# A change to a kernel

A Trainium2 kernel in raw Bass. Each change is traced through the code before it is run; then its result is given, and at the end why.

## The inputs

From the reference program:

~~~python
D_MODEL = 1024
BATCH = 1
SEQ = 1024
DEPTH = 1
DEC_BATCH = 8
DEC_SEQ = 1
PAST_LEN = 2048
PAGE_SIZE = 128
N_HEADS = 8
KV_HEADS = 2
HEADS_PER_GROUP = N_HEADS // KV_HEADS
HEAD_DIM = 64
Q_DIM = N_HEADS * HEAD_DIM
KV_DIM = KV_HEADS * HEAD_DIM
CMP_LEN = 32
CMP_STRIDE = 16
CMP_HID = 2 * HEAD_DIM
SEL_LEN = 64
N_SEL_BLOCKS = 16
WINDOW = 512
Q_BLOCK = 128
GM_GROUPS = 4
GM_CHUNK = 128
GM_DIM = D_MODEL // 2
GM_GROUP_DIM = GM_DIM // GM_GROUPS
D_FF = -(-8 * D_MODEL // (3 * 256)) * 256
PLE_DIM = 256
N_BUCKETS = 32
MAX_DISTANCE = 128
EPS = 1e-6
NEG_INF = -1e30
FORCE_SCORE = 1e6
IN_DIM = Q_DIM + 6 * KV_DIM + 3 * N_HEADS + 2 * GM_DIM + 2 * D_MODEL
kernel_name = 'nsa_gmlp_parallel_hybrid_step'
~~~

The reference program's inputs, by name, type and shape:

~~~text
x_prompt: float32 [1, 1024, 1024]
x_sample: float32 [8, 1, 1024]
cache_cmp_kv: float32 [1, 160, 128, 2, 2, 64]
cache_slc_kv: float32 [1, 160, 128, 2, 2, 64]
state_win_kv: float32 [1, 8, 512, 2, 2, 64]
page_table: int32 [8, 16]
p_prompt: float32 [1, 1, 1024, 256]
p_sample: float32 [1, 8, 1, 256]
rel_bias: float32 [32, 8]
ln_mix_pre: float32 [1, 1024]
w_in: float32 [1, 1024, 4376]
cmp_pe_k: float32 [1, 32, 64]
cmp_w1_k: float32 [1, 2048, 128]
cmp_w2_k: float32 [1, 128, 64]
cmp_pe_v: float32 [1, 32, 64]
cmp_w1_v: float32 [1, 2048, 128]
cmp_w2_v: float32 [1, 128, 64]
gm_ln_g: float32 [1, 512]
gm_ln_b: float32 [1, 512]
gm_ws: float32 [1, 4, 128, 128]
gm_bs: float32 [1, 4, 128]
w_branch_nsa: float32 [1, 512, 1024]
w_branch_gm: float32 [1, 512, 1024]
w_out: float32 [1, 1024, 1024]
ln_mix_post: float32 [1, 1024]
ln_ffn_pre: float32 [1, 1024]
w_ffn_gate: float32 [1, 1024, 2816]
w_ffn_up: float32 [1, 1024, 2816]
w_ffn_down: float32 [1, 2816, 1024]
ln_ffn_post: float32 [1, 1024]
w_ple: float32 [1, 256, 1024]
w_ple_gate: float32 [1, 1024, 1024]
ln_ple_post: float32 [1, 1024]
~~~

## The kernel

This version passes the check below. Parts that the changes do not touch are left out, as marked.

~~~python
from contextlib import ExitStack
import concourse.bass as bass
from concourse import mybir
F32 = mybir.dt.float32
F32R = mybir.dt.float32r
I32 = mybir.dt.int32
ALU = mybir.AluOpType
ACT = mybir.ActivationFunctionType
AX = mybir.AxisListType.X
P = 128
D = 1024
T = 1024
B = 8
N = T + B
NT = 3
NW = N // NT
DC = D // P
TT = T // P
FFN_PARTS = (6, 6, 5, 5)
FP = max(FFN_PARTS)
# ... lines 21 to 25 left out
NSEL = 33
# ... lines 27 to 35 left out
def tokens(ap):
    return ap.rearrange("p (n w) -> p n w", n=NT)
def chunks(ap, n):
    return ap.rearrange("p (c t) -> p c t", c=n)
class Core:
    pass
class Stage:
    def __init__(self, k, name):
        self.k, self.name, self.stack, self.mine = k, name, ExitStack(), []
# ... lines 45 to 47 left out
    def sems(self, names):
        new = [self.k.nc.alloc_semaphore(f"{self.name}_{n}") for n in names.split()]
        self.mine += new
        return new
# ... lines 52 to 58 left out
def build(nc, g, out, scratch, kept):
    with ExitStack() as ctx:
# ... lines 61 to 65 left out
        sizes = {"X": DC * N, "H": DC * N, "Z": 21360, "W": 2048, "CW": 4096}
        sb("slab", [P, sum(sizes.values()) + 8])
# ... lines 68 to 73 left out
        k.X = place("X", "X", [P, DC, N])
        k.HL = place("HL", "X", [P, DC, N], F32R)
# ... lines 76 to 80 left out
        k.XL = place("XL", "Z", [P, DC, N], F32R)
        k.W = place("W", "W", [P, 2, DC, P])
        k.CW = place("CW", "CW", [P, 4096])
        k.WS = place("WS", "CW", [P, 2, 2, DC, P], F32R)
        k.E = sb("E", [P, 5632])
        k.R1 = sb("R1", [P, N])
        k.ident = sb("ident", [P, P])
        k.ones = sb("ones", [P, P])
        k.gains = sb("gains", [P, 5, DC])
        k.gtok = sb("gtok", [P, TT, 24])
        k.gfm = sb("gfm", [24, B])
        k.pid = sb("pid", [P, B], I32)
        k.relb = sb("relb", [33, H])
        k.tiny = sb("tiny", [P, 16])
        k.kvtok = k.Z[:, 0:9 * KV].rearrange("p (t f) -> p t f", f=KV)
        o = 9 * KV
        k.Q = chunks(k.Z[:, o:o + 4 * N], 4)
        k.KT3 = chunks(k.Z[:, o + 3 * N:o + 6 * N], 3)
        o += 4 * N
        k.KT = chunks(k.Z[:, o:o + 2 * N], 2)
        o += 2 * N
        k.OG = chunks(k.Z[:, o:o + 4 * N], 4)
        o += 4 * N
        k.ON = chunks(k.Z[:, o:o + 4 * N], 4)
        k.ONr = k.Z[:, o:o + 4 * N]
        k.MT = chunks(k.Z[:, 0:8 * N], 8)
# ... lines 107 to 112 stand in the diff
        k.KC = k.E[:, 0:9 * P].rearrange("p (b n) -> p b n", b=9)
        k.VC = k.E[:, 9 * P:18 * P].rearrange("p (b n) -> p b n", b=9)
        k.QS8 = k.Hr[:, 8192:8256].rearrange("p (b h) -> p b h", b=B)
        k.OC = k.E[:, 5176:5240].rearrange("p (b h) -> p b h", b=B)
        k.BB = k.ON[:, 0:2, 0:704]
        k.S = samples(k.ONr[:, 2 * N:2 * N + 704])
        k.unit = k.ONr[:, 704:832]
        k.GT = k.ONr[:, 832:960]
        k.cmp_past = [k.ONr[:, 0:4096], k.Hr[:, 0:4096]]
        k.w1 = k.CW[:].rearrange("p (kv c m) -> p kv c m", kv=2, c=16)
        k.cmp_gathered = [ctx.enter_context(nc.semaphore(f"cmp_gathered_{i}")) for i in range(2)]
        k.w1_in = ctx.enter_context(nc.semaphore("w1_in"))
        k.kv_stored = ctx.enter_context(nc.semaphore("kv_stored"))
        xr = k.X[:].rearrange("p c t -> p (c t)")
        k.past = [x[:, 4096 * i:4096 * (i + 1)] for x in (xr, k.Hr) for i in range(2)]
        k.gathered = [ctx.enter_context(nc.semaphore(f"gathered_{i}")) for i in range(4)]
        k.NB = k.E[:, 2304:4352].rearrange("p (h j) -> p h j", h=H)
        k.BC = k.E[:, 4352:5304].rearrange("p (h m) -> p h m", h=H)
        k.WM = k.E[:, 5304:5432]
        k.used = []
        load_x(k)
        norm_stage(k, "norm1", k.X, spill=True)
        project_kv(k)
        project_quv(k)
        spatial_gate(k)
        compress(k)
        forget_semaphores(k)
        select_blocks(k)
        sample_attention(k)
        bias_tables(k)
        prompt_attention(k)
# ... lines 144 to 155 stand in the diff
    with Stage(k, "load") as st:
        xtok = k.Z[:, 0:9 * D].rearrange("p (t f) -> p t f", f=D)
        ps = st.psum("ps", [P, 4, 1024])
        x_in = st.sems(" ".join(f"x_in_{t}" for t in range(9)))
        eye_in, const_in, ones_set, transposed, copied, rel_in, rel_sub, pid_in, pid_mul = st.sems(
            "eye_in const_in ones_set transposed copied rel_in rel_sub pid_in pid_mul")
        pid1 = st.stack.enter_context(nc.sbuf_tensor("pid1", [P, B + 1], I32))
        far = st.stack.enter_context(nc.sbuf_tensor("far", [32, H], F32))
        block = st.block()
        @block.sync
        def _(sp):
            sp.dma_start(k.ident[:], g["eye"]).then_inc(eye_in, 16)
            for t in range(TT):
                sp.dma_start(xtok[:, t, :], g["x_prompt"][t * P:(t + 1) * P, :]).then_inc(x_in[t], 16)
            sp.dma_start(xtok[0:B, TT, :], g["x_sample"]).then_inc(x_in[TT], 16)
            for i, n in enumerate(("ln_mix_pre", "ln_mix_post", "ln_ffn_pre", "ln_ffn_post", "ln_ple_post")):
                sp.dma_start(k.gains[:, i, :], g[n].rearrange("a (c p) -> p (a c)", p=P),
                             allow_slow_non_contiguous=True).then_inc(const_in, 16)
            sp.wait_ge(const_in, 5 * 16)
        @block.scalar
        def _(act):
            act.dma_start(k.relb[0:32, :], g["rel_bias"]).then_inc(rel_in, 16)
            act.dma_start(far[:], g["rel_bias"][31:32, :].to_broadcast([32, H])).then_inc(rel_in, 16)
            for i in range(16):
                act.dma_start(pid1[8 * i:8 * i + 8, 0:B],
                              g["page_table"][:, i:i + 1].rearrange("b i -> i b").to_broadcast([8, B]),
# ... lines 182 to 184 left out
        def _(pool):
# ... lines 186 to 188 left out
            nc.gpsimd.tensor_tensor(k.pid[:], pid1[:, 0:B], pid1[:, B:B + 1].to_broadcast([P, B]),
                                    ALU.add).then_inc(pid_mul, 1)
            pool.wait_ge(pid_mul, 2)
        @block.tensor
        def _(pe):
            pe.wait_ge(eye_in, 16)
            for t in range(9):
                m = P if t < TT else B
                pe.wait_ge(x_in[t], 16)
                if t >= 4:
                    pe.wait_ge(copied, t - 3)
                for c in range(DC):
                    last = nc.tensor.transpose(ps[:, t % 4, c * P:c * P + m], xtok[0:m, t, c * P:(c + 1) * P],
                                               k.ident[0:m, 0:m])
                last.then_inc(transposed, 1)
        @block.vector
        def _(dve):
            nc.vector.memset(k.ones[:], 1.0 / D).then_inc(ones_set, 1)
            nc.vector.memset(k.relb[32:33, :], NEG).then_inc(ones_set, 1)
            for t in range(9):
                m = P if t < TT else B
                dve.wait_ge(transposed, t + 1)
                nc.vector.tensor_copy(k.X[:, :, t * P:t * P + m],
                                      ps[:, t % 4].rearrange("p (c t) -> p c t", c=DC)[:, :, 0:m]).then_inc(copied, 1)
            dve.wait_ge(rel_in, 32)
            nc.vector.tensor_tensor(k.relb[0:32, :], k.relb[0:32, :], far[:], ALU.subtract).then_inc(rel_sub, 1)
            dve.wait_ge(rel_sub, 1)
            dve.wait_ge(ones_set, 2)
            dve.wait_ge(copied, 9)
def forget_semaphores(k):
# ... lines 219 to 232 stand in the diff
        def adds_before(c, pool):
            return sum((x in on_pool) == pool for x in range(c + 1))
        block = st.block()
        @block.sync
        def _(sp):
            if spill:
                sp.dma_start(k.kept, k.X[:].rearrange("p c t -> p (c t)")).then_inc(spilled, 16)
# ... lines 240 to 246 stand in the diff
            act.wait_ge(inverse, 2)
# ... lines 248 to 260 stand in the diff
                else:
                    dve.wait_ge(summed, c)
                    nc.vector.tensor_tensor(ssq, ssq, sq[:, c % 2, :], ALU.add).then_inc(summed, 1)
            dve.wait_ge(mean, 1)
            nc.vector.tensor_scalar(tokens(rstd), ps[:, :, 0:NW], EPS, None, ALU.add).then_inc(inverse, 1)
            dve.wait_ge(inverse, 1)
            nc.vector.reciprocal(rstd, rstd).then_inc(inverse, 1)
            dve.wait_ge(root, 1)
            if residual is None:
                return
            gain = k.gains[:, residual, :]
            def add(c):
                dve.wait_ge(scaled, c + 1)
                nc.vector.tensor_tensor(k.X[:, c, :], onto[:, c, :], ring[:, c % 4, :], ALU.add).then_inc(added, 1)
            for c in range(DC):
                if c >= 4:
                    if c - 4 in on_pool:
                        dve.wait_ge(added_pool, adds_before(c - 4, True))
                    else:
                        dve.wait_ge(added, adds_before(c - 4, False))
                nc.vector.scalar_tensor_tensor(out=ring[:, c % 4, :], in0=src[:, c, :], scalar=gain[:, c:c + 1],
                                               in1=rstd, op0=ALU.mult, op1=ALU.mult).then_inc(scaled, 1)
                if c and c - 1 not in on_pool:
                    add(c - 1)
            add(DC - 1)
            dve.wait_ge(added, DC - len(on_pool))
        @block.gpsimd
        def _(pool):
            if residual is not None:
                for n, c in enumerate(on_pool):
                    pool.wait_ge(scaled, c + 1)
                    nc.gpsimd.tensor_tensor(k.X[:, c, :], onto[:, c, :], ring[:, c % 4, :], ALU.add).then_inc(added_pool, 1)
                pool.wait_ge(added_pool, len(on_pool))
class NormSplit:
    def __init__(self, k, st, gain, rstd):
        self.k, self.gain, self.rstd = k, gain, rstd
        self.scaled, self.hi_done, self.lo_done = st.sems("h_scaled h_hi h_lo")
        self.ring = chunks(k.E[:, 2 * N:5 * N], 3)
    def vector(self, dve):
        k, nc = self.k, self.k.nc
        def scale(c):
            if c >= 3:
                dve.wait_ge(self.lo_done, c - 2)
            nc.vector.scalar_tensor_tensor(out=self.ring[:, c % 3, :], in0=k.X[:, c, :], scalar=k.gains[:, self.gain, c:c + 1],
# ... lines 305 to 319 left out
def gemm_tile(k, acc, s, src, nk):
    for c in range(nk):
        for n in range(NT):
            last = k.nc.tensor.matmul(acc[:, s, n, 0:NW], k.W[:, s, c, :], src[:, c, n * NW:(n + 1) * NW],
                                      start=(c == 0), stop=(c == nk - 1))
    return last
def split_tile(k, acc, s, ws, hi, lo, nk, first=0, more=False, wait=None):
    for c in range(first, nk):
        if wait is not None:
            wait[0].wait_ge(wait[1], c + 1)
        for part, src in ((0, hi), (0, lo), (1, hi)):
            for n in range(NT):
                last = k.nc.tensor.matmul(acc[:, s, n, 0:NW], k.WS[:, ws, part, c, :], src[:, c, n * NW:(n + 1) * NW],
                                          start=(c == 0 and part == 0 and src is hi), stop=(c == nk - 1 and part == 1 and not more))
# ... lines 334 to 340 left out
def project_kv(k):
    nc, g, out, w = k.nc, k.g, k.out, k.g["w_in"]
    with Stage(k, "kv") as st:
        acc = st.psum("acc", [P, 2, NT, 512])
        tp = st.psum("tp", [P, 2, 512])
        mm_done, acc_free, evacuated, tr_done, tp_free, samples_copied, hi_done, split_done, slot_ok = st.sems(
            "mm_done acc_free evacuated tr_done tp_free samples_copied hi_done split_done slot_ok")
        tmp = chunks(k.E[:, 0:2 * N], 2)
# ... lines 349 to 382 left out
        def _(pe):
            pe.sem_inc(mm_done, 2)
            pe.sem_inc(tr_done, 6)
            with pe.Fori(0, 3) as i:
                for s in range(2):
                    pe.wait_ge(split_done, 2 * i + s + 3)
                    pe.wait_ge(acc_free, 2 * i + s + 1)
# ... lines 390 to 394 left out
            pe.wait_ge(acc_free, 7)
# ... lines 396 to 411 left out
        def _(act):
            act.sem_inc(acc_free, 2)
            h.scalar(act)
            with act.Fori(0, 3) as i:
                for s in range(2):
                    act.wait_ge(mm_done, 2 * i + s + 3)
                    act.wait_ge(tr_done, 6 * i + 3 * s + 3)
                    nc.scalar.activation(tokens(tmp[:, s, :]), acc[:, s, :, 0:NW], ACT.Copy).then_inc(evacuated, 1)
                    if s == 0:
                        nc.scalar.activation(tokens(k.KT3[:, i, :]), acc[:, s, :, 0:NW], ACT.Copy).then_inc(acc_free, 1)
                    else:
                        act.wait_ge(evacuated, 2 * i + s + 1)
                        act.sem_inc(acc_free, 1)
            act.wait_ge(mm_done, 9)
            act.wait_ge(tr_done, 6 + 15)
            nc.scalar.activation(tokens(tmp[0:24, 0, :]), acc[0:24, 0, :, 0:NW], ACT.Sigmoid).then_inc(evacuated, 1)
# ... lines 428 to 449 left out
def project_quv(k):
    nc, w = k.nc, k.g["w_in"]
    with Stage(k, "quv") as st:
        acc = st.psum("acc", [P, 2, NT, 512])
        tp = st.psum("tp", [P, 2, 512])
        mm_done, acc_free, tr_done, tp_free, hi_done, split_done, slot_ok = st.sems(
            "mm_done acc_free tr_done tp_free hi_done split_done slot_ok")
        tmp = chunks(k.ONr[:, 0:2 * N], 2)
# ... lines 458 to 476 left out
        def _(pe):
            pe.sem_inc(mm_done, 2)
            pe.sem_inc(tr_done, 6)
            with pe.Fori(0, 2) as i:
                for s in range(2):
                    pe.wait_ge(split_done, 2 * i + s + 3)
                    pe.wait_ge(acc_free, 2 * i + s + 1)
                    split_tile(k, acc, s, s, k.HH, k.HL, DC).then_inc(mm_done, 1)
            with pe.Fori(0, 2) as i:
                for s in range(2):
                    pe.wait_ge(split_done, 2 * i + s + 7)
                    pe.wait_ge(acc_free, 2 * i + s + 5)
                    split_tile(k, acc, s, s, k.HH, k.HL, DC).then_inc(mm_done, 1)
            with pe.Fori(0, 2) as i:
                for s in range(2):
                    pe.wait_ge(split_done, 2 * i + s + 11)
                    pe.wait_ge(acc_free, 2 * i + s + 9)
                    split_tile(k, acc, s, s, k.HH, k.HL, DC).then_inc(mm_done, 1)
                for s in range(2):
                    pe.wait_ge(acc_free, 2 * i + s + 2 + 8 + 1)
# ... lines 497 to 517 left out
        def _(act):
            act.sem_inc(acc_free, 2)
            with act.Fori(0, 2) as i:
                for s in range(2):
                    act.wait_ge(mm_done, 2 * i + s + 3)
                    nc.scalar.activation(tokens(k.Q[:, 2 * i + s, :]), acc[:, s, :, 0:NW], ACT.Copy,
                                         scale=HD ** -0.5).then_inc(acc_free, 1)
            with act.Fori(0, 2) as i:
                for s in range(2):
                    act.wait_ge(mm_done, 2 * i + s + 7)
                    nc.scalar.activation(tokens(k.OG[:, 2 * i + s, :]), acc[:, s, :, 0:NW],
                                         ACT.Gelu_apprx_tanh).then_inc(acc_free, 1)
            with act.Fori(0, 2) as i:
                for s in range(2):
                    act.wait_ge(mm_done, 2 * i + s + 11)
                    act.wait_ge(tr_done, 6 * i + 3 * s + 3)
                    nc.scalar.activation(tokens(tmp[:, s, :]), acc[:, s, :, 0:NW],
                                         ACT.Gelu_apprx_tanh).then_inc(acc_free, 1)
# ... lines 536 to 549 left out
def spatial_gate(k):
    nc, g, out = k.nc, k.g, k.out
    NG = 4
    with Stage(k, "gm") as st:
# ... lines 554 to 556 left out
        const_in, w_turned, w_masked, stats, norm, v_ready, mixed, biased, mixed_free, smp_t, smp, stores = st.sems(
# ... lines 558 to 612 left out
        def _(dve):
# ... lines 614 to 623 left out
            nc.vector.tensor_scalar(rs, mv[:, :, 1], EPS, None, ALU.add).then_inc(norm, 1)
# ... lines 625 to 640 left out
            for a, b, m in ((0, TT, P), (TT, 9, B)):
                v = k.vtok[0:m, a:b, :]
                last = nc.vector.tensor_tensor(v, v, bb[0:m, :].unsqueeze(1).to_broadcast([m, b - a, GM]), ALU.add)
                last.then_inc(stats if a == 0 else v_ready, 1)
            dve.wait_ge(stats, 31)
            for q in range(NG):
                dve.wait_ge(mixed, q + 1)
                nc.vector.tensor_tensor(mix[:, q % 2, :].rearrange("p (c t) -> p c t", c=TT),
                                        ps[:, q % 2].rearrange("p (c t) -> p c t", c=TT),
                                        bs[:, q, :].unsqueeze(1).to_broadcast([P, TT, P]), ALU.add).then_inc(mixed_free, 1)
# ... lines 651 to 653 left out
            for q in range(NG):
                nc.vector.tensor_scalar(vs[:, q, :], sp_[:, q * B:(q + 1) * B], w00[:, q:q + 1], bs[:, q, 0:1],
                                        ALU.mult, ALU.add).then_inc(smp, 1)
# ... lines 657 to 663 left out
def compress(k):
    nc, g = k.nc, k.g
    with Stage(k, "cmp") as st:
# ... lines 667 to 670 left out
        prompt_in, regrouped_k, regrouped_v, w_in, w2_cleared, w2_placed, pe_done, pe_copied, tr_done, tp_copied, pre_done, silu_done, kv_done, kv_copied = st.sems(
            "prompt_in regrouped_k regrouped_v w_in w2_cleared w2_placed pe_done pe_copied tr_done tp_copied pre_done silu_done kv_done kv_copied")
        G = [x.rearrange("p (r f) -> p r f", r=16) for x in k.cmp_past]
        RG = [k.W[:].rearrange("p a c m -> p (a c m)")[:, 0:2048], k.E[:, 3584:5632]]
        TR = k.Hr[:, 4096:8192].rearrange("p (kv c g n) -> p kv c g n", kv=2, c=8, g=2)
        w1 = k.w1
        sh = k.E[:, 2304:2816].rearrange("p (kv g n) -> p kv g n", kv=2, g=2)
        w2k = k.E[:, 2816:3072].rearrange("p (g m) -> p g m", g=2)
        w2v = k.E[:, 3072:3136]
        pos = k.E[:, 3136:3168].rearrange("p (kv c) -> p kv c", kv=2)
# ... lines 681 to 808 left out
def select_blocks(k):
    nc, g = k.nc, k.g
    R = B * H
    with Stage(k, "sel") as st:
        ps = st.psum("ps", [P, 8, 512])
        cleared, q_placed, const_in, scored, negated, exped, inverted, scaled, turned, turned_out, imp1, imp1_out, imp, imp_out, placed, out_c, ranked, row, widened, mask_turned, mask_out, bias_out, tables, cleared_self, oc_out, lg, qf = st.sems(
            "cleared q_placed const_in scored negated exped inverted scaled turned turned_out imp1 imp1_out imp imp_out placed "
# ... lines 816 to 832 left out
        SC = room(36, R)[:, 0:NSEL]
        before = room(NSEL * NSEL, R)
# ... lines 835 to 843 left out
        sq = "p (j i) -> p j i"
# ... lines 845 to 890 left out
        def _(dve):
            nc.vector.memset(QS, 0.0).then_inc(cleared, 1)
            nc.vector.memset(k.QS8, 0.0).then_inc(cleared, 1)
            nc.vector.tensor_copy(relb64.rearrange("p (b h) -> p b h", b=B), k.relb[:].unsqueeze(1).to_broadcast([33, B, H])).then_inc(lg, 1)
            dve.wait_ge(cleared, 2)
# ... lines 896 to 912 left out
            for i in range(2):
# ... lines 914 to 916 left out
                for x in (16, 21):
                    nc.vector.tensor_tensor(bb[0:B, :, x, :], own[:, 32 * i:32 * i + 32].rearrange("p (b h) -> p b h", h=H),
                                            ps[0:B, 2, 160:168].unsqueeze(1).to_broadcast([B, 4, H]), ALU.add).then_inc(tables, 1)
# ... lines 920 to 938 left out
            one = SC.unsqueeze(1).to_broadcast([R, NSEL, NSEL])
            other = SC.unsqueeze(2).to_broadcast([R, NSEL, NSEL])
            nc.vector.tensor_tensor(C1.rearrange(sq, j=NSEL), one, other, ALU.is_gt).then_inc(ranked, 1)
            nc.vector.tensor_tensor(C2.rearrange(sq, j=NSEL), one, other, ALU.is_equal).then_inc(ranked, 1)
# ... lines 943 to 945 left out
            nc.vector.tensor_tensor(C1, C1, C2, ALU.add).then_inc(ranked, 1)
            dve.wait_ge(ranked, 4)
            nc.vector.tensor_reduce(cnt, C1.rearrange(sq, j=NSEL), AX, ALU.add).then_inc(ranked, 1)
# ... lines 949 to 958 left out
            for i in range(2):
                nc.vector.tensor_tensor(samples(k.BB[:, i, :])[:, :, 0:16, :],
                                        ps[:, 2, 0:128].rearrange("p (r h) -> p r h", h=H).unsqueeze(1).to_broadcast([P, 4, 16, H]),
                                        MASK[:, 32 * i:32 * i + 32].rearrange("p (b h) -> p b h", h=H).unsqueeze(2)
                                        .to_broadcast([P, 4, 16, H]), ALU.add).then_inc(tables, 1)
# ... lines 964 to 972 left out
def sample_attention(k):
    nc, g = k.nc, k.g
    with Stage(k, "smp") as st:
# ... lines 976 to 979 left out
        win_in = st.sems(" ".join(f"win_in_{j}" for j in range(4)))
        tr_done, copied_even, copied_odd, scored, added, maxed, max_turned, max_out, diag, max_spread, centred, exped, summed, sum_spread, inverted, factor, p_ready, pv_done, o_cleared, o_copied, o_turned, o_done, turn_now = st.sems(
            "tr_done copied_even copied_odd scored added maxed max_turned max_out diag max_spread centred exped summed sum_spread "
            "inverted factor p_ready pv_done o_cleared o_copied o_turned o_done turn_now")
        copied = (copied_even, copied_odd)
        G = [x.rearrange("p (r f) -> p r f", r=16) for x in k.past]
        GW = k.CW[:].rearrange("p (j r f) -> p j r f", j=4, r=4)
        kT = k.E[:, 2304:2304 + 2048].rearrange("p (u n) -> p u n", u=4)
# ... lines 988 to 990 left out
        M1, dg, L1, F = (k.ONr[:, o + 64 * i:o + 64 * (i + 1)] for i in range(4))
# ... lines 992 to 1023 left out
        def _(pe):
            with pe.Fori(0, 2) as i:
                for u in range(20):
# ... lines 1027 to 1033 left out
                    for x in range(4):
                        src = G[j][:, 4 * q + x, 0:P] if q < 4 else GW[:, j, x, 0:P]
                        last = nc.tensor.transpose(tp[:, u % 4, x * P:(x + 1) * P], src, k.ident[:])
# ... lines 1037 to 1048 left out
                pe.wait_ge(summed, 2 * i + 2)
# ... lines 1050 to 1074 left out
        def _(dve):
# ... lines 1076 to 1078 left out
            with dve.Fori(0, 2) as i:
                def add(pair):
                    dve.wait_ge(scored, 4 * i + 2 * pair + 2)
                    x = k.S[:, 2 * pair:2 * pair + 2]
                    y = sc[:, pair, 0:352].rearrange("p (b c h) -> p b c h", b=2, h=H)
                    z = k.BB[:, bass.ds(i, 1), pair * 352:(pair + 1) * 352].rearrange("p a (b c h) -> p (a b) c h", b=2, h=H)
                    for c0, c1, m in ((0, 16, P), (17, 21, P), (16, 17, B), (21, 22, B)):
                        nc.vector.tensor_tensor(x[0:m, :, c0:c1, :], y[0:m, :, c0:c1, :], z[0:m, :, c0:c1, :], ALU.add).then_inc(added, 1)
                for u in range(1, 20, 2):
                    dve.wait_ge(tr_done, 20 * i + u + 1)
                    nc.vector.tensor_copy(kT[:, u % 4, :], tp[:, u % 4, :]).then_inc(copied_odd, 1)
                    if u == 13:
                        add(0)
                add(1)
# ... lines 1093 to 1105 left out
                for r, (c0, c1) in enumerate(parts):
                    nc.vector.tensor_reduce(L1.rearrange(by_branch, r=2, b=4)[:, r], pb[:, :, c0:c1, :].rearrange("p b c h -> p b h c"),
                                            AX, ALU.add).then_inc(summed, 1)
                dve.wait_ge(sum_spread, i + 1)
                nc.vector.reciprocal(F, misc[:, 64:128]).then_inc(inverted, 1)
                dve.wait_ge(inverted, i + 1)
                gates = k.GT.rearrange("p (r x) -> p r x", r=2)[:, :, bass.ds(32 * i, 32)]
                nc.vector.tensor_tensor(F.rearrange("p (r x) -> p r x", r=2), F.rearrange("p (r x) -> p r x", r=2), gates,
                                        ALU.mult).then_inc(factor, 1)
                dve.wait_ge(factor, i + 1)
                for r, (c0, c1) in enumerate(parts):
                    f = F[:, 32 * r:32 * r + 32].rearrange("p (b h) -> p b h", b=4).unsqueeze(2).to_broadcast([P, 4, c1 - c0, H])
# ... lines 1118 to 1123 left out
                for gr in range(2):
                    h0 = slice(gr * HD, (gr + 1) * HD)
                    nc.vector.tensor_tensor(k.ON[h0, :, bass.ds(4 * i + T, 4)],
                                            misc[h0, P:2 * P].rearrange("p (b h) -> p h b", b=4)[:, 4 * gr:4 * gr + 4, :],
                                            k.OC[h0, bass.ds(4 * i, 4), 4 * gr:4 * gr + 4].rearrange("p b h -> p h b"),
                                            ALU.add).then_inc(o_done, 1)
            dve.wait_ge(o_done, 4)
def bias_tables(k):
    nc, g = k.nc, k.g
    with Stage(k, "bias") as st:
        ps = st.psum("ps", [P, 4, 512])
        pc = st.psum("pc", [P, 512])
        const_in, repeated, row_done, row_out, shifted, turned_in, cmp_done, cmp_set, cmp_out, gates = st.sems(
# ... lines 1137 to 1182 left out
def prompt_attention(k):
    nc = k.nc
    with Stage(k, "att") as st:
# ... lines 1186 to 1189 left out
        q_ready, scored_s, scored_w, exp_s, exp_w, exp_c, biased, negated, factor, p_ready, pt_done, pt_copied, pv_done, o_copied, turn_cmp = st.sems(
# ... lines 1191 to 1204 left out
        x_back, = st.sems("x_back")
        block = st.block()
        @block.sync
        def _(sp):
            sp.dma_start(k.X[:].rearrange("p c t -> p (c t)"), k.kept).then_inc(x_back, 16)
# ... lines 1210 to 1271 left out
        def _(act):
            def exps(tile, c, gr):
# ... lines 1274 to 1276 left out
                for j, (done, src, dst) in enumerate((
# ... lines 1278 to 1281 left out
                    nc.scalar.activation(dst, src, ACT.Exp, bias=nm[gr][:, j:j + 1],
# ... lines 1283 to 1319 left out
        def _(dve):
# ... lines 1321 to 1326 left out
            def biases_and_maxima(tile, c, gr):
# ... lines 1328 to 1331 left out
                ab = (2 * c + gr) * adds + sum(8 * (3 + (x >= 4)) for x in range(t))
# ... lines 1333 to 1336 left out
                nc.vector.tensor_tensor(x, x, nb, ALU.add).then_inc(biased, 1)
# ... lines 1338 to 1342 left out
                nc.vector.tensor_tensor(x, x, nb, ALU.add).then_inc(biased, 1)
                if len(wb) == 5:
                    nc.vector.tensor_tensor(sW[:, 0:P], sW[:, 0:P], k.WM, ALU.add).then_inc(biased, 1)
                x = sW[:, CMP:CMP + NCP]
                a = 56 - 8 * t
                nc.vector.tensor_tensor(x, x, k.BC[:, hd, a:a + NCP].rearrange("p a m -> p (a m)"), ALU.add).then_inc(biased, 1)
# ... lines 1349 to 1383 left out
def merge(k):
    nc, g, w = k.nc, k.g, k.g["w_in"]
    with Stage(k, "merge") as st:
        acc = st.psum("acc", [P, 2, NT, 512])
        mm = st.sems("gates_done branch_done")
        sig, gated, merged, slot_open, hi_done, split_done, slot_ok = st.sems(
            "sig gated merged slot_open hi_done split_done slot_ok")
        SA = chunks(k.E[:, 0:2 * N], 2)
        TM = chunks(k.E[:, 2 * N:4 * N], 2)
# ... lines 1393 to 1412 left out
        def _(pe):
            pe.sem_inc(mm[0], 1)
            pe.sem_inc(mm[1], 1)
            with pe.Fori(0, 8) as m:
                for j in range(2):
# ... lines 1418 to 1421 left out
                    pe.wait_ge(gated, 2 * m + j + 2)
# ... lines 1423 to 1433 left out
        def _(act):
            act.sem_inc(sig, 2)
            h.scalar(act)
            with act.Fori(0, 8) as m:
                for j in range(2):
                    act.wait_ge(mm[0], 2 * m + j + 2)
                    act.wait_ge(gated, 2 * m + j + 1)
                    nc.scalar.activation(tokens(SA[:, j, :]), acc[:, 0, :, 0:NW], ACT.Sigmoid).then_inc(sig, 1)
        @block.vector
        def _(dve):
            dve.sem_inc(gated, 2)
            dve.sem_inc(merged, 1)
            h.vector(dve)
            with dve.Fori(0, 8) as m:
                dve.wait_ge(merged, m + 1)
                for j in range(2):
                    dve.wait_ge(sig, 2 * m + j + 3)
                    dve.wait_ge(mm[1], 2 * m + j + 2)
                    nc.vector.tensor_tensor(tokens(TM[:, j, :]), tokens(SA[:, j, :]), acc[:, 1, :, 0:NW], ALU.mult).then_inc(gated, 1)
                dve.wait_ge(gated, 2 * m + 4)
                nc.vector.tensor_tensor(k.MT[:, bass.ds(m, 1), :].rearrange("p a t -> p (a t)"), TM[:, 0, :], TM[:, 1, :],
                                        ALU.add).then_inc(merged, 1)
            dve.wait_ge(merged, 9)
def one(ap, m):
    return tokens(ap[:, bass.ds(m, 1), :].rearrange("p a t -> p (a t)"))
def out_projection(k):
    nc, g = k.nc, k.g
    with Stage(k, "out") as st:
# ... lines 1462 to 1467 stand in the diff
        block = st.block()
        @block.sync
        def _(sp):
            with sp.Fori(0, 4) as i:
                for s in range(2):
                    sp.wait_ge(split_done, 2 * i + s + 1)
                    sp.dma_start(k.W[:, s, :, :], weight(g["w_out"], (2 * i + s) * P)).then_inc(k.wfull[s], 16)
            sp.wait_ge(m_lo, DC)
            sp.dma_start(k.Z[:, 0:DC * N], k.kept).then_inc(x_back, 16)
            sp.wait_ge(x_back, 16)
        @block.gpsimd
        def _(pool):
            pool.sem_inc(split_done, 2)
            with pool.Fori(0, 4) as i:
                for s in range(2):
                    pool.wait_ge(k.wfull[s], 16 * i + base[s] + 16)
                    pool.wait_ge(mm_done, 2 * i + s + 1)
                    pool.sem_inc(slot_ok, 1)
                    split_weights(k, pool, s, s, DC, hi_done, 2 * i + s, split_done)
        @block.tensor
        def _(pe):
            pe.sem_inc(mm_done, 2)
            with pe.Fori(0, 4) as i:
                for s in range(2):
                    pe.wait_ge(split_done, 2 * i + s + 3)
                    pe.wait_ge(acc_free, 2 * i + s + 1)
                    split_tile(k, acc, s, s, k.HH, k.HL, DC, wait=(pe, m_lo) if s == 0 else None).then_inc(mm_done, 1)
        @block.scalar
        def _(act):
            act.sem_inc(acc_free, 2)
            for c in range(DC):
                nc.scalar.activation(k.HH[:, c, :], k.MT[:, c, :], ACT.Copy).then_inc(m_hi, 1)
            with act.Fori(0, 4) as i:
# ... lines 1501 to 1512 stand in the diff
        acc = st.psum("acc", [P, 2, NT, 512])
        gate_done, up_done, silu_done, gated, down_done, acc_free, hi_done, split_done, slot_ok, a_hi, a_lo, x_back = st.sems(
            "gate_done up_done silu_done gated down_done acc_free hi_done split_done slot_ok a_hi a_lo x_back")
        done = (gate_done, up_done)
        free = (silu_done, gated)
# ... lines 1518 to 1523 stand in the diff
            m0 = sum(FFN_PARTS[:p])
            parts.append((nf, m0, 2 * m0 + 8 * p, m0 + 4 * p, 8 * p))
        for s in range(2):
            k.wcount[s] += (sum(FFN_PARTS) + 4 * len(FFN_PARTS)) * 16
        block = st.block()
        @block.sync
        def _(sp):
            for nf, m0, t0, s0, d0 in parts:
                with sp.Fori(0, nf) as m:
                    for s in range(2):
                        sp.wait_ge(split_done, 2 * m + (t0 + s + 1))
                        sp.dma_start(k.W[:, s, :, :], weight(g[("w_ffn_gate", "w_ffn_up")[s]], m * P + m0 * P)).then_inc(k.wfull[s], 16)
                with sp.Fori(0, 4) as i:
                    for s in range(2):
                        sp.wait_ge(split_done, 2 * i + (t0 + 2 * nf + s + 1))
                        sp.dma_start(k.W[:, s, 0:nf, :], weight(g["w_ffn_down"][m0 * P:(m0 + nf) * P, :], (2 * i + s) * P)).then_inc(k.wfull[s], 16)
            sp.wait_ge(gate_done, sum(FFN_PARTS) + 1)
            sp.wait_ge(up_done, sum(FFN_PARTS) + 1)
            sp.dma_start(k.X[:].rearrange("p c t -> p (c t)"), k.kept).then_inc(x_back, 16)
            sp.wait_ge(x_back, 16)
        @block.gpsimd
        def _(pool):
            pool.sem_inc(split_done, 2)
            for nf, m0, t0, s0, d0 in parts:
                for s in range(2):
                    pool.wait_ge(k.wfull[s], base[s] + 16 * s0 + 16)
                    pool.wait_ge(down_done, d0 + s + 1)
                    split_weights(k, pool, s, s, DC, hi_done, t0 + s, split_done)
                with pool.Fori(1, nf) as m:
                    for s in range(2):
                        pool.wait_ge(k.wfull[s], 16 * m + (base[s] + 16 * s0 + 16))
                        pool.wait_ge(done[s], m + (m0 + 1))
                        pool.sem_inc(slot_ok, 1)
                        split_weights(k, pool, s, s, DC, hi_done, 2 * m + (t0 + s), split_done)
                for s in range(2):
                    pool.wait_ge(k.wfull[s], base[s] + 16 * (s0 + nf) + 16)
                    pool.wait_ge(done[s], m0 + nf + 1)
                    split_weights(k, pool, s, s, nf, hi_done, t0 + 2 * nf + s, split_done)
                with pool.Fori(1, 4) as i:
                    for s in range(2):
                        pool.wait_ge(k.wfull[s], 16 * i + (base[s] + 16 * (s0 + nf) + 16))
                        pool.wait_ge(down_done, 2 * i + (d0 + s + 1))
                        pool.sem_inc(slot_ok, 1)
                        split_weights(k, pool, s, s, nf, hi_done, 2 * i + (t0 + 2 * nf + s), split_done)
        @block.tensor
        def _(pe):
# ... lines 1570 to 1572 left out
            for nf, m0, t0, s0, d0 in parts:
                for s in range(2):
                    pe.wait_ge(split_done, t0 + s + 3)
                    pe.wait_ge(acc_free, d0 + s + 1)
                    split_tile(k, acc, s, s, k.HH, k.HL, DC, wait=(pe, h.lo_done) if t0 + s == 0 else None).then_inc(done[s], 1)
                with pe.Fori(1, nf) as m:
                    for s in range(2):
                        pe.wait_ge(split_done, 2 * m + (t0 + s + 3))
                        pe.wait_ge(free[s], m + (m0 + 1))
                        split_tile(k, acc, s, s, k.HH, k.HL, DC).then_inc(done[s], 1)
                for s in range(2):
                    pe.wait_ge(split_done, t0 + 2 * nf + s + 3)
                    pe.wait_ge(free[s], m0 + nf + 1)
                    if s == 0:
                        pe.wait_ge(a_lo, m0 + nf)
                        split_tile(k, acc, s, s, k.AH, k.AL, nf - 1, more=True)
                        pe.wait_ge(a_lo, m0 + nf + 1)
                        split_tile(k, acc, s, s, k.AH, k.AL, nf, first=nf - 1).then_inc(down_done, 1)
                    else:
                        split_tile(k, acc, s, s, k.AH, k.AL, nf).then_inc(down_done, 1)
                with pe.Fori(1, 4) as i:
                    for s in range(2):
                        pe.wait_ge(split_done, 2 * i + (t0 + 2 * nf + s + 3))
                        pe.wait_ge(acc_free, 2 * i + (d0 + s + 1))
                        split_tile(k, acc, s, s, k.AH, k.AL, nf).then_inc(down_done, 1)
        @block.scalar
        def _(act):
            act.sem_inc(silu_done, 1)
            act.sem_inc(acc_free, 2)
            h.scalar(act)
            for nf, m0, t0, s0, d0 in parts:
                with act.Fori(0, nf) as m:
                    act.wait_ge(gate_done, m + (m0 + 2))
                    act.wait_ge(gated, m + (m0 + 1))
                    nc.scalar.activation(tokens(SL), acc[:, 0, :, 0:NW], ACT.Silu).then_inc(silu_done, 1)
                    act.wait_ge(gated, m + (m0 + 2))
                    nc.scalar.activation(one(k.AH, m), tokens(GU), ACT.Copy).then_inc(a_hi, 1)
                if d0 == 0:
                    with act.Fori(0, 4) as i:
# ... lines 1612 to 1617 stand in the diff
            dve.sem_inc(a_lo, 1)
            h.vector(dve)
            for nf, m0, t0, s0, d0 in parts:
                with dve.Fori(0, nf) as m:
                    dve.wait_ge(silu_done, m + (m0 + 2))
                    dve.wait_ge(up_done, m + (m0 + 2))
                    dve.wait_ge(a_lo, m + (m0 + 1))
# ... lines 1625 to 1630 stand in the diff
                            dve.wait_ge(down_done, 2 * i + (d0 + s + 3))
# ... lines 1632 to 1638 stand in the diff
        acc = st.psum("acc", [P, 2, NT, 512])
        tp = st.psum("tp", [P, 2, 512])
        p_in, tr_done, tr_copied, gate_done, e_done, sig, gated, hi_done, split_done, slot_ok, x_hi, x_lo = st.sems(
            "p_in tr_done tr_copied gate_done e_done sig gated hi_done split_done slot_ok x_hi x_lo")
# ... lines 1643 to 1648 stand in the diff
        block = st.block()
        @block.sync
        def _(sp):
            sp.dma_start(ptok[:, 0:TT, :], g["p_prompt"].rearrange("(t p) f -> p t f", p=P)).then_inc(p_in, 16)
            sp.dma_start(ptok[0:B, TT, :], g["p_sample"]).then_inc(p_in, 16)
            with sp.Fori(0, 8) as m:
                sp.wait_ge(split_done, m + 1)
                sp.dma_start(k.W[:, 0, 0:8, :], weight(g["w_ple_gate"], m * P)).then_inc(k.wfull[0], 16)
                sp.wait_ge(e_done, m + 1)
                sp.dma_start(k.W[:, 1, 0:2, :], weight(g["w_ple"], m * P)).then_inc(k.wfull[1], 16)
        @block.tensor
        def _(pe):
            pe.sem_inc(gate_done, 1)
            pe.sem_inc(e_done, 1)
            pe.wait_ge(p_in, 32)
            for c in range(2):
                for q in range(3):
                    n = 3 * c + q
                    if n >= 2:
                        pe.wait_ge(tr_copied, n - 1)
                    if q < 2:
                        for t in range(4):
                            last = nc.tensor.transpose(tp[:, n % 2, t * P:(t + 1) * P], ptok[:, 4 * q + t, c * P:(c + 1) * P], k.ident[:])
                    else:
                        last = nc.tensor.transpose(tp[:, n % 2, 0:B], ptok[0:B, TT, c * P:(c + 1) * P], k.ident[0:B, 0:B])
                    last.then_inc(tr_done, 1)
            pe.wait_ge(tr_copied, 6)
            with pe.Fori(0, 8) as m:
                pe.wait_ge(split_done, m + 2)
                pe.wait_ge(sig, m + 1)
                split_tile(k, acc, 0, 0, k.HH, k.XL, DC, wait=(pe, x_lo)).then_inc(gate_done, 1)
                pe.wait_ge(k.wfull[1], 16 * m + base[1] + 16)
                pe.wait_ge(gated, m + 1)
                gemm_tile(k, acc, 1, pT, 2).then_inc(e_done, 1)
        @block.gpsimd
        def _(pool):
            pool.sem_inc(split_done, 1)
            with pool.Fori(0, 8) as m:
                pool.wait_ge(k.wfull[0], 16 * m + base[0] + 16)
                pool.wait_ge(gate_done, m + 1)
                pool.sem_inc(slot_ok, 1)
                split_weights(k, pool, 0, 0, DC, hi_done, m, split_done)
        @block.scalar
        def _(act):
            act.sem_inc(sig, 1)
            for c in range(DC):
                nc.scalar.activation(k.HH[:, c, :], k.X[:, c, :], ACT.Copy).then_inc(x_hi, 1)
            with act.Fori(0, 8) as m:
# ... lines 1697 to 1702 stand in the diff
            for c in range(DC):
                dve.wait_ge(x_hi, c + 1)
                nc.vector.tensor_tensor(k.XL[:, c, :], k.X[:, c, :], k.HH[:, c, :].bitcast(F32), ALU.subtract).then_inc(x_lo, 1)
            for c in range(2):
                for q in range(3):
                    n = 3 * c + q
# ... lines 1709 to 1719 stand in the diff
        ps = st.psum("ps", [P, 4, 1024])
        turned, copied, stores = st.sems("turned copied stores")
        yt = k.Z[:, 0:9 * D].rearrange("p (t f) -> p t f", f=D)
        block = st.block()
        @block.tensor
        def _(pe):
            for t in range(9):
                m = P if t < TT else B
                if t >= 4:
                    pe.wait_ge(copied, t - 3)
                for c in range(DC):
                    last = nc.tensor.transpose(ps[0:m, t % 4, c * P:(c + 1) * P], k.X[:, c, t * P:t * P + m], k.ident[:])
                last.then_inc(turned, 1)
        @block.vector
        def _(dve):
            for t in range(9):
                m = P if t < TT else B
                dve.wait_ge(turned, t + 1)
                nc.vector.tensor_copy(yt[0:m, t, :], ps[0:m, t % 4, :]).then_inc(copied, 1)
        @block.sync
        def _(sp):
            for t in range(9):
                sp.wait_ge(copied, t + 1)
                if t < TT:
                    sp.dma_start(k.out["y_p"][t * P:(t + 1) * P, :], yt[:, t, :]).then_inc(stores, 16)
                else:
# ... lines 1746 to 1823 left out
~~~

## The check

Each version is built for the chip and then run in the instruction-level simulator with its race detector on. The run must end, and the outputs must be finite and agree with the reference within bounds. A version can fail by a data race, a semaphore race, a deadlock, NaN or inf, wrong values, a read of memory that it has not written, or a refusal by the build. The simulator fills memory that was never written with NaN and refuses most reads of bytes that still belong to an earlier tile.

## Change 1, to the kernel above

~~~diff
--- before.py
+++ after.py
@@ -107,6 +107,8 @@
         k.MX = chunks(k.Z[:, 8 * N:16 * N], 8)
         k.MTX = k.MT
         k.F = chunks(k.Z[:, 2 * FP * N:(2 * FP + 8) * N], 8)
+        k.sq = chunks(k.E[:, 2 * N:4 * N], 2)
+        k.ssq = k.E[:, 4 * N:5 * N]
         k.wfull = [ctx.enter_context(nc.semaphore(f"weights_full_{i}")) for i in range(2)]
         k.wcount = [0, 0]
         k.vtok = k.E[:, 0:9 * GM].rearrange("p (t f) -> p t f", f=GM)
@@ -144,12 +146,12 @@
         forget_semaphores(k)
         merge(k)
         out_projection(k)
-        norm_stage(k, "mix_post", k.MX, residual=1, onto=k.MT)
+        norm_stage(k, "mix_post", k.MX, residual=1, onto=k.MT, known=True)
         norm_stage(k, "ffn_pre", k.X, spill=True)
         ffn(k)
-        norm_stage(k, "ffn_post", k.F, residual=3, onto=k.X)
+        norm_stage(k, "ffn_post", k.F, residual=3, onto=k.X, known=True)
         ple(k)
-        norm_stage(k, "ple_post", k.F, residual=4, onto=k.X)
+        norm_stage(k, "ple_post", k.F, residual=4, onto=k.X, known=True)
         store_y(k)
 def load_x(k):
     nc, g = k.nc, k.g
@@ -219,14 +221,28 @@
     k.nc.clear_and_free_semaphores(k.used)
     k.nc.all_engine_barrier()
     k.used = []
-def norm_stage(k, name, src, residual=None, onto=None, spill=False):
+class SquareSum:
+    def __init__(self, k, st):
+        self.k = k
+        self.cleared, self.squared, self.summed = st.sems("ssq_cleared ssq_squared ssq_summed")
+    def start(self, dve):
+        self.k.nc.vector.memset(self.k.ssq, 0.0).then_inc(self.summed, 1)
+        dve.sem_inc(self.summed, 1)
+    def square(self, act, chunk, m, s):
+        act.wait_ge(self.summed, m + 1)
+        self.k.nc.scalar.activation(tokens(self.k.sq[:, s, :]), chunk, ACT.Square).then_inc(self.squared, 1)
+    def add(self, dve, m, s):
+        k = self.k
+        dve.wait_ge(self.squared, m + 1)
+        dve.wait_ge(self.summed, m + 2)
+        k.nc.vector.tensor_tensor(k.ssq, k.ssq, k.sq[:, s, :], ALU.add).then_inc(self.summed, 1)
+def norm_stage(k, name, src, residual=None, onto=None, spill=False, known=False):
     nc = k.nc
     with Stage(k, name) as st:
         ps = st.psum("ps", [P, NT, 512])
         squared, summed, mean, inverse, root, scaled, added_pool, added, spilled = st.sems(
             "squared summed mean inverse root scaled added_pool added spilled")
-        sq = chunks(k.E[:, 2 * N:4 * N], 2)
-        ssq = k.E[:, N:2 * N]
+        sq, ssq = k.sq, k.ssq
         rstd = k.R1[:] if name == "norm1" else k.E[:, 0:N]
         ring = chunks(k.E[:, N:5 * N], 4)
         on_pool = (0, 2, 3, 5, 6)
@@ -240,7 +256,7 @@
                 sp.wait_ge(spilled, 16)
         @block.scalar
         def _(act):
-            for c in range(DC):
+            for c in range(0 if known else DC):
                 if c >= 2:
                     act.wait_ge(summed, c - 1)
                 nc.scalar.activation(sq[:, c % 2, :], src[:, c, :], ACT.Square).then_inc(squared, 1)
@@ -248,13 +264,14 @@
             nc.scalar.activation(rstd, rstd, ACT.Sqrt).then_inc(root, 1)
         @block.tensor
         def _(pe):
-            pe.wait_ge(summed, DC)
+            if not known:
+                pe.wait_ge(summed, DC)
             for n in range(NT):
                 last = nc.tensor.matmul(ps[:, n, 0:NW], k.ones[:], ssq[:, n * NW:(n + 1) * NW], start=True, stop=True)
             last.then_inc(mean, 1)
         @block.vector
         def _(dve):
-            for c in range(DC):
+            for c in range(0 if known else DC):
                 dve.wait_ge(squared, c + 1)
                 if c == 0:
                     nc.vector.tensor_copy(ssq, sq[:, 0, :]).then_inc(summed, 1)
@@ -1462,6 +1479,7 @@
         acc = st.psum("acc", [P, 2, NT, 512])
         mm_done, acc_free, hi_done, split_done, slot_ok, m_hi, m_lo, x_back = st.sems(
             "mm_done acc_free hi_done split_done slot_ok m_hi m_lo x_back")
+        squares = SquareSum(k, st)
         base = list(k.wcount)
         for s in range(2):
             k.wcount[s] += 4 * 16
@@ -1501,12 +1519,19 @@
                 for s in range(2):
                     act.wait_ge(mm_done, 2 * i + s + 3)
                     nc.scalar.activation(one(k.MX, 2 * i + s), acc[:, s, :, 0:NW], ACT.Copy).then_inc(acc_free, 1)
+                    act.wait_ge(acc_free, 2 * i + s + 3)
+                    squares.square(act, one(k.MX, 2 * i + s), 2 * i + s, s)
             act.wait_ge(acc_free, 10)
         @block.vector
         def _(dve):
             for c in range(DC):
                 dve.wait_ge(m_hi, c + 1)
                 nc.vector.tensor_tensor(k.HL[:, c, :], k.MT[:, c, :], k.HH[:, c, :].bitcast(F32), ALU.subtract).then_inc(m_lo, 1)
+            squares.start(dve)
+            with dve.Fori(0, 4) as i:
+                for s in range(2):
+                    squares.add(dve, 2 * i + s, s)
+            dve.wait_ge(squares.summed, DC + 2)
 def ffn(k):
     nc, g = k.nc, k.g
     with Stage(k, "ffn") as st:
@@ -1518,6 +1543,7 @@
         SL = k.E[:, 0:N]
         GU = k.E[:, N:2 * N]
         h = NormSplit(k, st, 2, k.E[:, 0:N])
+        squares = SquareSum(k, st)
         base = list(k.wcount)
         parts = []
         for p, nf in enumerate(FFN_PARTS):
@@ -1612,6 +1638,11 @@
                         for s in range(2):
                             act.wait_ge(down_done, 2 * i + s + 3)
                             nc.scalar.activation(one(k.F, 2 * i + s), acc[:, s, :, 0:NW], ACT.Copy).then_inc(acc_free, 1)
+                if nf + m0 == sum(FFN_PARTS):
+                    with act.Fori(0, 4) as i:
+                        for s in range(2):
+                            act.wait_ge(acc_free, 2 * i + (d0 + s + 3))
+                            squares.square(act, one(k.F, 2 * i + s), 2 * i + s, s)
         @block.vector
         def _(dve):
             dve.sem_inc(gated, 1)
@@ -1625,6 +1656,9 @@
                     nc.vector.tensor_tensor(tokens(GU), tokens(SL), acc[:, 1, :, 0:NW], ALU.mult).then_inc(gated, 1)
                     dve.wait_ge(a_hi, m + (m0 + 1))
                     nc.vector.tensor_tensor(one(k.AL, m), tokens(GU), one(k.AH, m).bitcast(F32), ALU.subtract).then_inc(a_lo, 1)
+                last_part = nf + m0 == sum(FFN_PARTS)
+                if last_part:
+                    squares.start(dve)
                 if d0:
                     with dve.Fori(0, 4) as i:
                         for s in range(2):
@@ -1632,7 +1666,10 @@
                             dve.wait_ge(acc_free, 2 * i + (d0 - 8 + s + 3))
                             nc.vector.tensor_tensor(one(k.F, 2 * i + s), one(k.F, 2 * i + s), acc[:, s, :, 0:NW],
                                                     ALU.add).then_inc(acc_free, 1)
+                            if last_part:
+                                squares.add(dve, 2 * i + s, s)
             dve.wait_ge(acc_free, 8 * len(parts) + 2)
+            dve.wait_ge(squares.summed, DC + 2)
 def ple(k):
     nc, g = k.nc, k.g
     with Stage(k, "ple") as st:
@@ -1643,6 +1680,7 @@
         ptok = k.E[:, 2 * N:2 * N + 9 * 256].rearrange("p (t f) -> p t f", f=256)
         pT = chunks(k.Z[:, 8 * N:10 * N], 2)
         SA = k.E[:, 0:N]
+        squares = SquareSum(k, st)
         base = list(k.wcount)
         for s in range(2):
             k.wcount[s] += 8 * 16
@@ -1697,6 +1735,8 @@
                 act.wait_ge(gate_done, m + 2)
                 act.wait_ge(gated, m + 1)
                 nc.scalar.activation(tokens(SA), acc[:, 0, :, 0:NW], ACT.Sigmoid).then_inc(sig, 1)
+                act.wait_ge(gated, m + 2)
+                squares.square(act, one(k.F, m), m, 0)
         @block.vector
         def _(dve):
             dve.sem_inc(gated, 1)
@@ -1709,11 +1749,14 @@
                     dve.wait_ge(tr_done, n + 1)
                     a, w = (q * 512, 512) if q < 2 else (T, B)
                     nc.vector.tensor_copy(pT[:, c, a:a + w], tp[:, n % 2, 0:w]).then_inc(tr_copied, 1)
+            squares.start(dve)
             with dve.Fori(0, 8) as m:
                 dve.wait_ge(sig, m + 2)
                 dve.wait_ge(e_done, m + 2)
                 nc.vector.tensor_tensor(one(k.F, m), tokens(SA), acc[:, 1, :, 0:NW], ALU.mult).then_inc(gated, 1)
+                squares.add(dve, m, 0)
             dve.wait_ge(gated, 9)
+            dve.wait_ge(squares.summed, DC + 2)
 def store_y(k):
     nc = k.nc
     with Stage(k, "store") as st:
~~~

### Trace

1. Hunks in diff order.
- `build`: names `k.sq` = E[2N:4N] (2064..4128) and `k.ssq` = E[4N:5N] (4128..5160), with N = 1032; E holds 5632 columns.
- Calls: `known=True` for mix_post, ffn_post and ple_post.
- `SquareSum`: three semaphores; `start`, `square`, `add`.
- `norm_stage`: ssq moves from E[N:2N] to E[4N:5N]; with `known`, the ACT and DVE square loops and PE's `summed` wait go.
- `out_projection`: ACT squares MX chunks, DVE sums them.
- `ffn`: ACT squares F in the last part; DVE clears ssq, then adds.
- `ple`: ACT squares F into slot 0 only; DVE adds.
- Each of the three stages ends with `dve.wait_ge(squares.summed, DC + 2)`.

2. `norm_stage` layout. `ring` = E[N:5N], so ssq is now ring slot 3 and sq is slots 1 and 2. Could a ring write destroy ssq before PE reads it? The DVE scale comes after `dve.wait_ge(root, 1)`, and root follows inverse, mean and the last matmul. Ring writes therefore follow PE's reads. `rstd` is E[0:N] or R1 and stays disjoint.

3. Removed waits. With `known`, PE has no `summed` wait. Who writes ssq first? The preceding stage does, and its DVE ends with `summed >= 10`. The increments are 1 (memset) + 1 (`sem_inc`) + 8 (adds) = 10, so every add has landed when DVE leaves the block. Stage exit lines are left out; the passing code already hands X, F and MX across that boundary. The DVE `inverse` path still waits on `mean`, and ACT on `inverse`.

4. `out_projection`, counts. acc_free starts at 2 and the copy of tile m raises it to m+3. ACT waits `2 * i + s + 3`, which is m+3, before it reads MX chunk m. First trip 3, middle (m=4) 7, last 10: exact. `add` m=0 needs squared 1 and summed 2; m=7 needs squared 8 and summed 9 (2 + 7 adds). The final value is 10. DVE's m_lo work does not depend on the squares, and PE's tiles wait on acc_free, which ACT raises before each square. No cycle forms. `x_back` fills Z[0:8N], clear of E and MX.

5. Slot reuse with two slots. `square` m waits summed >= m+1. For m=2 that is 3, so memset, `sem_inc` and add 0 have landed, and add 0 was the reader of slot 0. For m=7 it is 8: adds 0..5 have landed, and slot 1 was last read by add 5. Covered.

6. `ffn`. `h.ring` = E[2N:5N] covers both sq and ssq. Its last uses are the hi and lo splits of chunks 5, 6 and 7, long before the fourth part; PE's gates and ups need `lo_done`, and DVE has waited for later products of those. The parts have d0 = 0, 8, 16, 24, with nf = 5, m0 = 17 in the last, and 5+17 = 22 = `sum(FFN_PARTS)`. ACT waits acc_free >= 27+m. Before the last part's DVE adds the value is 2+24 = 26, and add m raises it to 27+m: exact at 27, 31 and 34. DVE raises acc_free before it waits for `squared`, so ACT can move. SL = E[0:N] and GU = E[N:2N] stay apart. No deadlock.

7. `ple`, overlaps. `ptok` = E[2064:4368] overlaps sq slot 0 and ssq's first 240 columns. Does `squares.start` overwrite it too early? DVE has waited `tr_done` up to 6, so all transposes have read ptok. ACT's first square also waits `gated >= 2`, after that point in DVE's program. Closed.

8. `ple`, one slot. `squares.square(act, one(k.F, m), m, 0)` waits summed >= m+1, proving adds up to m-2 only, while add m-1 read the same slot. Is that a race? ACT also waits `gated >= m+2`, raised by multiply m, which DVE issues after add m-1. The Trainium skill's PSUM page calls VectorE's queue strict FIFO, and its VectorE page says the next op starts only when the pipe empties; with that, add m-1 has finished reading. For m=1: gated 3 comes from multiply 1, behind add 0. The order rests on the engine's FIFO and not on a direct semaphore, so a little doubt remains.

9. Operands. ACT Square writes fp32 SBUF from SBUF in matching [P, 3, 344] shapes. DVE adds two fp32 [P, N] SBUF operands, all starting at partition 0. The PE matmul is 344 columns per bank. All are legal. Nine extra semaphores come after `forget_semaphores`; counting the printed names from merge onward gives around a hundred, below the 256 on the core, of which some are reserved.

10. `start` itself:
`memset(self.k.ssq, 0.0).then_inc(self.summed, 1)` then `dve.sem_inc(self.summed, 1)`.
Nothing stands between the two. Is the second increment ordered after the first? The Trainium skill's PSUM page distinguishes engine instructions from sequencer-only ones: the sequencer waits only for dispatch of the earlier instruction, so a bare increment can fire while the memset runs. summed reaches 1 from either of them.

11. Who waits for 1? `act.wait_ge(self.summed, m + 1)` at m=0. That wait can be met by the memset's completion or by the bare increment. Data do not suffer: square 0 writes sq, not ssq, and `add` 0 waits for 2, needing both. But two unordered increments can each meet one wait, which is a semaphore race by the check's definition. It first appears in `out_projection`, where ACT can reach the wait while `start` is still in flight, or before.

12. Comparison with printed offsets. Elsewhere bare increments come first on their engine (`dve.sem_inc(gated, 1)`), or, in `project_kv`, after `act.wait_ge(evacuated, 2 * i + s + 1)`, which orders earlier work before `act.sem_inc(acc_free, 1)`. In `start` no such wait exists. Whether the detector models the bare increment as able to overtake the memset cannot be read from the printed lines.

13. Weighing. Values, counts, overlaps and stage handover come out right, so wrong values, deadlock and stale reads are unlikely. The exposed place is the m=0 wait on `summed` in `out_projection`, met before the FIFO-reliant slot reuse in `ple`. The forecast is a semaphore race, with a pass close behind if the detector keeps a bare increment in order behind the memset.

Verdict before the run: it fails with a semaphore race (chance of passing: 44 in 100).

### Result

The version failed with a semaphore race.

~~~text
SemaphoreRace: Activation (I-8465) waits for semaphore $132 out_ssq_summed >= 1, which can be met by DVE (I-8504) (incremented it to 1) and also by DVE (I-8505) (incremented it to 2): on hardware the wait may pass after either.
~~~

## Trying a fix

Steps 10 and 11 found this fault. In the message, I-8504 is the memset of `start`, raising `out_ssq_summed` to 1, and I-8505 is the bare `dve.sem_inc`, raising it to 2; Activation I-8465 is the m=0 wait of `square`. The repair tried here is to order the second increment after the first. `start` serves all three stages.

~~~diff
--- before.py
+++ after.py
@@ -228,4 +228,5 @@
     def start(self, dve):
         self.k.nc.vector.memset(self.k.ssq, 0.0).then_inc(self.summed, 1)
+        dve.wait_ge(self.summed, 1)
         dve.sem_inc(self.summed, 1)
     def square(self, act, chunk, m, s):
~~~

The bare increment now follows the memset's increment, so a wait for 1 counts the memset and the other increment is ordered after it. Counts stay 1 + 1 + 8 = 10, and the new wait needs only the memset, so it cannot deadlock. The remaining risk is `ple`: its single slot is reused behind `gated`, with only DVE's queue order covering add m-1. A data race there could have been hidden, but a pass is likelier. Chance of passing: 77 in 100.

The patched version passed the check.

The pass confirms that the missing order in `start` was the fault; the patched version was not run on a chip. The patch cures it: the bare increment can no longer come first. It gives up only the freedom of DVE's sequencer to run past the memset in `start`, and keeps the whole change. The forecast's risk in `ple` drew no objection, which does not prove that reuse on hardware. No other printed place shows the same slip.

## Why change 1 failed

The deciding rule is that an increment which a wait did not count is safe when it is ordered after the wait, or after the increments that the wait counted. Here the bare increment had neither order. The Trainium skill's PSUM page gives the mechanism: a sequencer-only instruction waits only for the dispatch of earlier engine work.

Before the change `summed` had no bare increment: `norm_stage` raised it from the `tensor_copy` and from the adds.

By the code only the checker objects. Square 0 writes `sq`, not `ssq`, and `add` 0 waits for 2, so it needs both increments whichever came first.

The trace in hindsight. The forecast was right. Steps 10 and 11 decided it. The result settles step 12's doubt, since the detector does not hold the bare increment in order behind the memset's completion.

Step 12 is false in "Elsewhere bare increments come first on their engine", with `project_kv` as the sole exception: `pool.sem_inc(slot_ok, 1)` also stands inside loops, after waits on `wfull` and a done semaphore. Those waits do not change the verdict on `start`.

Recounted and correct: 1 + 1 + 8 = 10; `acc_free` 27, 31 and 34 in `ffn`; the 240-column overlap of `ptok` with `ssq`. Step 3 leaned on left-out stage exit lines. Step 8 overstates its ground in saying that the next op starts only when the pipe empties: the VectorE page it cites adds that an op which is not held starts earlier. Step 8's FIFO-reliant slot reuse remains in the patched version and drew no objection there.

To carry over. When a bare `sem_inc` follows an engine instruction's `then_inc` on the same semaphore, test every wait that could be met in either arrival order, even if the data stay safe. Where either increment could meet the wait, the increment that the wait did not count must be ordered after the wait, or after the increments that the wait counted. A wait between the two increments, as in the patch, is one way to give that order.
